# A change to a kernel

A Trainium2 kernel in raw Bass. Each change is traced through the code before it is run; then its result is given, and at the end why.

## The inputs

From the reference program:

~~~python
D_MODEL = 1024
BATCH = 1
SEQ = 512
DEPTH = 1
DEC_BATCH = 8
DEC_SEQ = 8
PAST_LEN = 4096
PAGE_SIZE = 128
N_META = 16
D_RNN = D_MODEL
RG_BLOCKS = 16
RG_BS = D_RNN // RG_BLOCKS
CONV_W = 4
RG_C = 8.0
GLA_HEADS = 4
GLA_DK = D_MODEL // 2 // GLA_HEADS
GLA_DV = D_MODEL // GLA_HEADS
GLA_RANK = 16
GLA_TAU = 16.0
GLA_CHUNK = 16
PEER_HEADS = 8
PEER_NKEYS = 128
PEER_EXPERTS = PEER_NKEYS * PEER_NKEYS
PEER_TOPK = 16
PEER_DQ = 256
PEER_BLOCK = 256
EPS = 1e-6
IN_SIZES = (D_RNN, D_RNN, GLA_HEADS * GLA_DK, GLA_HEADS * GLA_DK, GLA_HEADS * GLA_DV, GLA_HEADS * GLA_DV, GLA_RANK, D_MODEL, D_MODEL)
D_IN = D_RNN * 2 + GLA_HEADS * GLA_DK * 2 + GLA_HEADS * GLA_DV * 2 + GLA_RANK + D_MODEL * 2
kernel_name = 'hawk_gla_peer_hybrid_step'
F32 = jnp.float32
_drawn_inputs = setup_inputs
def setup_inputs(seed: int = 0) -> dict:
    key = jax.random.key(seed)
    ks = jax.random.split(key, 32)
    nrm = lambda i, shape, s: jax.random.normal(ks[i], shape, F32) * s
    u_lam = jax.random.uniform(ks[12], (DEPTH, D_RNN), F32, 0.9, 0.999)
    return {
        'x_prompt': nrm(0, (BATCH, SEQ, D_MODEL), 1.0),
        'x_sample': nrm(1, (DEC_BATCH, DEC_SEQ, D_MODEL), 1.0),
        'state_conv': nrm(2, (DEPTH, DEC_BATCH, CONV_W - 1, D_RNN), 1.0),
        'state_rglru': nrm(3, (DEPTH, DEC_BATCH, D_RNN), 0.5),
        'state_gla': nrm(4, (DEPTH, DEC_BATCH, GLA_HEADS, GLA_DK, GLA_DV), 0.3),
        'meta': nrm(5, (N_META, D_MODEL), 1.0),
        'norm1_g': 1.0 + nrm(6, (DEPTH, D_MODEL), 0.02),
        'w_in': nrm(7, (DEPTH, D_MODEL, D_IN), D_MODEL ** -0.5),
        'conv_w': nrm(8, (DEPTH, CONV_W, D_RNN), CONV_W ** -0.5),
        'conv_b': nrm(9, (DEPTH, D_RNN), 0.02),
        'rg_wa': nrm(10, (DEPTH, RG_BLOCKS, RG_BS, RG_BS), RG_BS ** -0.5),
        'rg_ba': nrm(11, (DEPTH, D_RNN), 0.02),
        'rg_wx': nrm(13, (DEPTH, RG_BLOCKS, RG_BS, RG_BS), RG_BS ** -0.5),
        'rg_bx': nrm(14, (DEPTH, D_RNN), 0.02),
        'rg_lam': jnp.log(u_lam) - jnp.log1p(-u_lam),
        'gla_wg': nrm(15, (DEPTH, GLA_RANK, GLA_HEADS * GLA_DK), GLA_RANK ** -0.5),
        'gla_bg': nrm(16, (DEPTH, GLA_HEADS * GLA_DK), 0.5),
        'gla_norm_g': 1.0 + nrm(17, (DEPTH, GLA_DV), 0.02),
        'w_pa': nrm(18, (DEPTH, D_RNN, D_MODEL), D_RNN ** -0.5),
        'w_pb': nrm(19, (DEPTH, GLA_HEADS * GLA_DV, D_MODEL), (GLA_HEADS * GLA_DV) ** -0.5),
        'w_out': nrm(20, (DEPTH, D_MODEL, D_MODEL), D_MODEL ** -0.5),
        'norm2_g': 1.0 + nrm(21, (DEPTH, D_MODEL), 0.02),
        'peer_wq': nrm(22, (DEPTH, D_MODEL, PEER_HEADS * PEER_DQ), D_MODEL ** -0.5),
        'peer_k1': nrm(23, (DEPTH, PEER_HEADS, PEER_NKEYS, PEER_DQ // 2), (PEER_DQ // 2) ** -0.5),
        'peer_k2': nrm(24, (DEPTH, PEER_HEADS, PEER_NKEYS, PEER_DQ // 2), (PEER_DQ // 2) ** -0.5),
        'peer_u': nrm(25, (DEPTH, PEER_EXPERTS, D_MODEL), D_MODEL ** -0.5),
        'peer_v': nrm(26, (DEPTH, PEER_EXPERTS, D_MODEL), PEER_HEADS ** -0.5),
        'normf_g': 1.0 + nrm(27, (D_MODEL,), 0.02),
    }
def setup_inputs(seed=0):
    import zlib
    import numpy as np
    out = dict(_drawn_inputs(seed))
    spreads = {}
    factors = {'rg_ba': 8.0, 'rg_bx': 7.768, 'gla_norm_g': 3.06, 'normf_g': 9.625, 'norm2_g': 2.903}
    for name, (base, spread) in spreads.items():
        noise = np.random.default_rng([zlib.crc32(name.encode()), seed]).standard_normal(out[name].shape)
        drawn = base * np.exp(spread * noise) if base else spread * noise
        out[name] = __import__('jax').numpy.asarray(drawn.astype(out[name].dtype))
    for name, factor in factors.items():
        out[name] = (out[name] * factor).astype(out[name].dtype)
    return out
~~~

## The kernel

This version passes the check below. Parts that the changes do not touch are left out, as marked.

~~~python
import numpy as np
import concourse.bass as bass
from concourse import mybir
from concourse.bass import ds
F32 = mybir.dt.float32
F32R = mybir.dt.float32r
U8 = mybir.dt.uint8
U32 = mybir.dt.uint32
ALU = mybir.AluOpType
ACT = mybir.ActivationFunctionType
AX = mybir.AxisListType.X
P = 128
D = 1024
KT = D // P
META, SEQ = 16, 512
NSEQ, DEC = 8, 8
TP = META + SEQ
T = TP + NSEQ * DEC
H2 = T // 2
TO = T - META
HO = TO // 2
OLAST = TO % P
EPS = 1e-6
HEADS, DK, DV, RANK = 4, 128, 256, 16
CT = (T + P - 1) // P
LAST = T - (CT - 1) * P
PREST = TP - (CT - 1) * P
# ... lines 28 to 30 left out
NGB = TO // GB
QT = 4
BQ = GB // QT
# ... lines 34 to 37 left out
N_Q, N_K, N_V, N_XA, N_ZA, N_R, N_GZ, N_PA, N_PB, N_OUT, N_WQ, N_U, N_D, N_END = (
# ... lines 39 to 42 left out
assert NGB == 2 * LOOP2 and TAIL == 4 and LOOP1 % 4 == 0
CONSTS = 16 * 8
def level_span(lv):
    hs = HALF[lv - 1]
    return (CT - 1) * P if hs > DEC else TP if hs == DEC else T
def level_tiles(lv):
    last = LAST if lv == 0 else level_span(lv) - (CT - 1) * P
# ... lines 50 to 60 left out
def build(nc, xT, trunk, up, down, cols, masks, ident, reset, segmask, iota, wgl, wg, gates, keys, conv0, h0,
          gla0, a_dram, g_dram, s_dram, yT, conv_out, h_out, gla_p, gla_s):
    def sem(name):
        return nc.semaphore(name).__enter__()
    base = 16512
    TB = KT * T * 4
    def at(name, shape, dt, off):
        return nc.alloc_sbuf_tensor_at(name, shape, dt, offset=base + off)
# ... lines 69 to 74 left out
    small = at("small", [P, 64], F32, o_const + 512)
# ... lines 76 to 78 left out
    rstd = at("rstd", [P, T], F32, o_const + 2560)
    o_x = o_const + 2560 + 2368
    x = at("x", [P, KT, T], F32, o_x)
    o_h = o_x + TB
    h_hi = at("h_hi", [P, KT, T], F32R, o_h)
    h_lo = at("h_lo", [P, KT, T], F32R, o_h + TB)
    r3 = o_h + 2 * TB
    r4 = r3 + TB
    r5 = r4 + CT * D * 4
    r6 = r5 + TB
    XPW = 3 + TP + NSEQ * (3 + DEC)
    r7 = r6 + KT * XPW * 4 + 32
    hn_raw = at("hn_raw", [P, KT, T], F32, r3)
    qk = at("qk", [P, KT, T], F32, r3)
    y_hi = at("y_hi", [P, KT, TO], F32R, r3)
    v_nat = at("v_nat", [P, CT, D], F32, r4)
    y_lo = at("y_lo", [P, KT, TO], F32R, r4)
    vT = at("vT", [P, KT, T], F32, r5)
    zed = [at(f"zed{i}", [P, HEADS, T], F32, r5 + i * TB // 2) for i in range(2)]
    o = at("o", [P, KT, T], F32, r5)
    hn2_raw = at("hn2_raw", [P, KT, T], F32, r6)
    xpad = at("xpad", [P, KT, XPW], F32, r6)
    g7 = r7
    attn = at("attn", [P, CT, HEADS, P], F32, g7)
# ... lines 103 to 109 stand in the diff
    k_seg = at("k_seg", [P, HEADS * DK], F32, g7 + 35072)
    end_cum = at("end_cum", [P, HEADS, 16], F32, g7 + 37120)
    segm = at("segm", [P, NSEQ], F32, o_const + 768)
    assert base + g7 + 37408 < 229368, g7
    wgl_sb = at("wgl_sb", [P, KT, RANK], F32, g7 + 19712)
    wg_sb = at("wg_sb", [RANK, HEADS * DK], F32, g7 + 20224)
    glT = at("glT", [RANK, T], F32, g7 + 22272)
    rst = at("rst", [P, T], F32, g7 + 24640)
# ... lines 118 to 142 stand in the diff
    scores = at("scores", [P, CT, 16, NK], F32, s3)
    oh2 = [at(f"oh2{i}", [P, QT, NK], F32R, s3 + 2048 * i) for i in range(RING)]
    oh1 = [at(f"oh1{i}", [P, QT, 2, NK], F32R, s3 + 8192 + 4096 * i) for i in range(RING)]
    row1 = [at(f"row1{i}", [P, QT, NK], F32, s3 + 45568 + 2048 * i) for i in range(RING)]
    gst = [at(f"gst{i}", [P, NK, GB], F32, s3 + 24576 + 8192 * i) for i in range(2)]
    g_hi = at("g_hi", [P, TO], F32R, s3 + 40960)
    g_lo = at("g_lo", [P, TO], F32, s3 + 40960 + 2304)
    s4 = s3 + 49152
    keys_sb = at("keys_sb", [P, PH, 2, NK], F32, s4)
    qh = [at(f"qh{i}", [P, 2, TO], F32, s4 + 8192 + 4736 * i) for i in range(2)]
    work = at("work", [P, 16, NK], F32, s4)
    cand = at("cand", [P, PH, TOPK, TOPK], F32, s4 + 8192)
    pick = at("pick", [P, PH, TOPK, TOPK], F32, s4 + 16384)
    ast = [at(f"ast{i}", [P, TO], F32, s4 + 24576 + 2368 * i) for i in range(4)]
    s5 = s4 + 24576 + 4 * 2368
    chosen = at("chosen", [P, CT, 3, P], F32, s5)
    chT = at("chT", [P, 3, TO], F32, s5 + 7680)
# ... lines 160 to 168 left out
    assert base + s6 + 6304 < 229368
    CB = E1G * TO * 4
    c_off = [o_h, o_h + CB] + [s3 + i * CB for i in range(5)] + [s5 + 7680 + 3 * TO * 4]
    place = ((7, 0), (5, 1), (3, 2), (4, 6))
    c_act, c_gate, c_hi, c_lo = (
        [at(f"{name}{i}", shape, dt, c_off[where[i]]) for i in range(2)] for name, shape, dt, where in (
            ("c_act", [P, E1G, TO], F32, place[0]), ("c_gate", [P, NGB, E1G, GB], F32, place[1]),
            ("c_hi", [P, E1G, TO], F32R, place[2]), ("c_lo", [P, E1G, TO], F32R, place[3])))
    assert 3 * CB >= 53760 and s3 + 4 * CB <= s4 + 24576 and s3 + 5 * CB <= c_off[7] and base + c_off[7] + CB < 229368
    assert base + o_h + 8 * TB + 2368 < 229368
    yraw = at("yraw", [P, KT, TO], F32, o_h)
    ps = nc.alloc_psum_tensor("ps", [P, 8, 512], F32)
    def pair(p):
        return ps[:, 2 * p:2 * p + 2, 0:H2]
    def opair(p):
        return ps[:, 2 * p:2 * p + 2, 0:HO]
    def halves(ap):
        return ap.rearrange("p (a b) -> p a b", a=2)
    def block(buf, m):
        return buf[:, ds(m, 1), :].rearrange("p o (a b) -> p (o a) b", a=2)
    def f(ap):
        return ap.bitcast(F32)
# ... lines 191 to 196 stand in the diff
    x_in = [sem(f"x_in{i}") for i in range(4)]
    sig_stored, zsa_in, sr_in, zsb_in = (sem(n) for n in ("sig_stored", "zsa_in", "sr_in", "zsb_in"))
    const_in = sem("const_in")
    rgw_in = sem("rgw_in")
    keys_in = sem("keys_in")
    raw_in = [sem(f"raw_in{i}") for i in range(4)]
    w_hi_done = sem("w_hi_done")
    w_split = sem("w_split")
    tile_done = sem("tile_done")
    pair_free = [sem(f"pair_free{i}") for i in range(2)]
    ones_set = sem("ones_set")
    masks_in = sem("masks_in")
    passed = sem("passed")
    sq_done, sq_used, ms_done, rms_done, nrm_done, hi_done, lo_done = (
        sem(n) for n in ("sq_done", "sq_used", "ms_done", "rms_done", "nrm_done", "hi_done", "lo_done"))
    dve_step, act_step = sem("dve_step"), sem("act_step")
    gl_done, gl_copied, z_done, z_read, lsig, cum_done = (
        sem(n) for n in ("gl_done", "gl_copied", "z_done", "z_read", "lsig", "cum_done"))
    vt_done, vt_copied = sem("vt_done"), sem("vt_copied")
    diff_done, exp_done, zed_done, zed_used, a_done, a_copied = (
        sem(n) for n in ("diff_done", "exp_done", "zed_done", "zed_used", "a_done", "a_copied"))
# ... lines 218 to 225 stand in the diff
        sem(n) for n in ("tap0", "conv_done", "gates_done", "ri_done", "ae_done", "w2_done", "sq2_done", "ya_done",
                         "yhi_done", "ylo_done"))
    states_done, mix_done, small_out = sem("states_done"), sem("mix_done"), sem("small_out")
    lam_abs, lam_exp = sem("lam_abs"), sem("lam_exp")
    sc_done, sc_copied = sem("sc_done"), sem("sc_copied")
    top_step, picked, gate_exp, chosen_done, ct_done, bank_read = (
        sem(n) for n in ("top_step", "picked", "gate_exp", "chosen_done", "ct_done", "bank_read"))
    a_stored = [sem(f"a_stored{i}") for i in range(4)]
    gparts_done, oh_done, ohg_done, g_mm, g_part, g_first = (
        sem(n) for n in ("gparts_done", "oh_done", "ohg_done", "g_mm", "g_part", "g_first"))
    g_stored = [sem(f"g_stored{i}") for i in range(2)]
    c_in = [sem(f"c_in{i}") for i in range(2)]
    c_raw, c_hi_done, c_lo_done = sem("c_raw"), sem("c_hi_done"), sem("c_lo_done")
    d_free = [sem(f"d_free{i}") for i in range(4)]
    y_done, y_out = sem("y_done"), sem("y_out")
    blk = nc.Block()
    with blk as b:
# ... lines 243 to 269 left out
        def _(pool):
            def split(j, n, free=True):
# ... lines 272 to 274 left out
                pool.sem_inc(passed, 1)
                nc.gpsimd.tensor_scalar(w_hi[j % 2][:, :, :], w_raw[j][:, :, :], 1.0, 1.0, ALU.mult, ALU.mult
# ... lines 277 to 286 left out
        def _(pe):
            def product(j, n, hi, lo, p, ready=None, every=False):
# ... lines 289 to 291 left out
                t0 = hi.shape[2] - 2 * w
                for k in range(KT):
                    if ready:
                        ready(k)
                    for part, (wt, act) in enumerate(((w_hi[s], hi), (w_hi[s], lo), (w_lo[s], hi))):
                        for a in range(2):
                            last = nc.tensor.matmul(
                                ps[:, 2 * p + a, 0:w], wt[:, k, :], act[:, k, t0 + a * w:t0 + (a + 1) * w],
# ... lines 300 to 306 left out
            def norm(r):
                pe.wait_ge(sq_used, KT * (r + 1))
                w = H2 if r == 0 else HO
                for a in range(2):
                    last = nc.tensor.matmul(ps[:, 4 + a, 0:w], ones[:, :], rstd[:, T - (2 - a) * w:T - (1 - a) * w],
# ... lines 312 to 315 left out
            def tile(n, act=(h_hi, h_lo)):
                pe.wait_ge(pair_free[n % 2], n // 2 + 1)
                product(n, n, *act, n % 2)
# ... lines 319 to 324 left out
            for a in range(2):
                for k in range(KT):
                    last = nc.tensor.matmul(ps[0:RANK, 4 + a, 0:H2], wgl_sb[:, k, :],
# ... lines 328 to 330 left out
            for h in range(HEADS):
                if h >= 2:
                    pe.wait_ge(z_read, 2 * (h - 1))
                for a in range(2):
                    last = nc.tensor.matmul(ps[:, 4 + 2 * (h % 2) + a, 0:H2], wg_sb[:, h * DK:(h + 1) * DK],
# ... lines 336 to 340 left out
            pe.wait_ge(z_read, 2 * HEADS)
            for c in range(CT):
                w = P if c < CT - 1 else LAST
                if c >= 2:
                    pe.wait_ge(vt_copied, c - 1)
                for m in range(KT):
                    last = nc.tensor.transpose(ps[0:w, 4 + 2 * (c % 2) + m // 4, (m % 4) * P:(m % 4 + 1) * P],
# ... lines 348 to 351 left out
            turn = 0
            for lv in range(8):
                tile(N_ZA + lv)
                if lv:
                    pe.wait_ge(zed_done, lv)
                for c, w in level_tiles(lv):
                    if turn >= 4:
                        pe.wait_ge(a_copied, turn - 3)
                    for h in range(HEADS):
                        z, zk = (qk, HEADS + h) if lv == 0 else (zed[lv % 2], h)
                        last = nc.tensor.matmul(ps[0:w, 4 + turn % 4, h * P:h * P + w], z[:, zk, c * P:c * P + w],
# ... lines 363 to 368 stand in the diff
                w, np_ = (P, P) if c < CT - 1 else (LAST, PREST)
                if c:
                    pe.wait_ge(s_done, 2 * c)
                for h in range(HEADS):
# ... lines 373 to 379 stand in the diff
                    h, d = g // 2, g % 2
                    b0 = 4 + g // 4
                    c0 = (g % 4) * P
                    last = nc.tensor.matmul(ps[:, b0, c0:c0 + w], v_nat[0:w, c, g * P:(g + 1) * P],
                                            attn[0:w, c, h, 0:w], start=True, stop=c == 0)
                    if c:
                        last = nc.tensor.matmul(ps[:, b0, c0:c0 + np_], st_p[:, h, d * P:(d + 1) * P],
                                                qk[:, h, c * P:c * P + np_], start=False, stop=True)
                last.then_inc(o_done, 1)
                pe.wait_ge(k_nat_done, c + 1)
                for hp in range(2):
                    for h in (2 * hp, 2 * hp + 1):
                        last = nc.tensor.matmul(ps[:, 7 - hp, (h % 2) * DV:(h % 2 + 1) * DV],
                                                k_nat[0:np_, h * DK:(h + 1) * DK],
                                                v_nat[0:np_, c, h * DV:(h + 1) * DV], start=True, stop=True)
# ... lines 395 to 408 stand in the diff
                pe.wait_ge(s_done, 2 * (CT + s))
                for hp in range(2):
                    for h in (2 * hp, 2 * hp + 1):
                        last = nc.tensor.matmul(ps[:, 7 - hp, (h % 2) * DV:(h % 2 + 1) * DV],
                                                k_seg[0:LAST, h * DK:(h + 1) * DK],
                                                v_nat[0:LAST, CT - 1, h * DV:(h + 1) * DV], start=True, stop=True)
                    last.then_inc(u_done, 1)
            pe.wait_ge(s_done, 2 * (CT + NSEQ))
            pe.wait_ge(o_norm, 1)
            pe.wait_ge(rgw_in, 16 * 3)
            for k in range(KT):
# ... lines 420 to 422 left out
                for g in range(2):
                    for a in range(2):
                        last = nc.tensor.matmul(ps[:, 4 + 2 * g + a, 0:H2], gate_w[:, g, k, :],
                                                xc[:, a * H2:(a + 1) * H2], start=True, stop=True)
# ... lines 427 to 430 left out
            for m in range(KT):
# ... lines 432 to 434 left out
                if m < HEADS:
# ... lines 436 to 438 left out
                    for d in range(2):
                        pe.wait_ge(osq_done, 2 * h + d + 1)
                        for a in range(2):
                            last = nc.tensor.matmul(ps[:, 4 + 2 * (h % 2) + a, 0:HO], ones[:, :],
# ... lines 443 to 449 left out
            with pe.Fori(0, PH // 2) as i:
                for j in range(4):
# ... lines 452 to 459 left out
                    for c in range(CT):
                        w = P if c < CT - 1 else OLAST
                        for side in range(2):
                            last = nc.tensor.matmul(
                                ps[0:w, 4 + c // 2, ((c % 2) * 2 + side) * P:((c % 2) * 2 + side + 1) * P],
# ... lines 465 to 471 left out
            for c in range(CT):
# ... lines 473 to 475 left out
                for q in range(3):
                    last = nc.tensor.transpose(ps[:, 4 + c % 4, q * P:q * P + w], chosen[0:w, c, q, :],
                                               idt[0:w, 0:w])
                last.then_inc(ct_done, 1)
            def gate_quad(q, n):
# ... lines 481 to 483 left out
                for t in range(QT):
                    last = nc.tensor.matmul(ps[:, 4 + 2 * (q % 2) + t // 2, (t % 2) * 2 * P:(t % 2 + 1) * 2 * P],
# ... lines 486 to 509 left out
        def _(act):
# ... lines 511 to 514 left out
            loads = ((col[:, :], cols), (idt[:, :], ident), (iot[:, :], iota), (lmask_in[:, :, :], masks),
                     (rst[:, :], reset), (segm[:, :], segmask), (wgl_sb[:, :, :], wgl), (wg_sb[:, :], wg))
            assert CONSTS == 16 * len(loads)
            for dst, src in loads:
                act.dma_start(dst, src).then_inc(const_in, 16)
            for p in range(2):
                act.sem_inc(pair_free[p], 1)
            for j in range(4):
                act.sem_inc(a_stored[j], 16)
            for j in range(2):
                act.sem_inc(g_stored[j], 16)
            epsc = small[:, 40:41]
            def norm(r, raw, split=True):
                t0 = META if r else 0
                for k in range(KT):
                    if r == 0:
                        act.wait_ge(x_in[k // 2], 16)
                    elif r == 1:
# ... lines 533 to 537 left out
                    A(sq[:, t0:], x[:, k, t0:], ACT.Square).then_inc(sq_done, 1)
                act.wait_ge(ms_done, r + 1)
                A(halves(rstd[:, t0:]), opair(2) if r else pair(2), ACT.Sqrt, bias=epsc, scale=1.0 / D
                  ).then_inc(rms_done, 1)
                if split:
                    for k in range(KT):
                        act.wait_ge(nrm_done, 8 * r + k + 1)
                        A(h_hi[:, k, t0:], raw[:, k, t0:], ACT.Copy).then_inc(hi_done, 1)
# ... lines 546 to 548 left out
            A(small[:, 16:24], small[:, 16:24], ACT.Exp, scale=-1.0).then_inc(lam_exp, 1)
            act.wait_ge(const_in, CONSTS)
            for h in range(HEADS):
# ... lines 552 to 554 left out
            act.wait_ge(z_read, 2 * HEADS)
            step(A(gtmp[:, :, :], gtmp[:, :, :], ACT.Exp, scale=-1.0), 1)
            A(gtmp[:, :, :], gtmp[:, :, :], ACT.Ln, bias=1.0).then_inc(lsig, 1)
            for n in range(8):
# ... lines 559 to 561 left out
                A(halves(qk[:, n, :]), pair(n % 2), ACT.Copy, scale=DK ** -0.5 if n < 4 else 1.0
# ... lines 563 to 568 left out
            def xa_tile(m):
                p = m % 2
                act.wait_ge(tile_done, N_XA + m + 1)
                A(xpad[:, m, 3:3 + H2], ps[:, 2 * p, 0:H2], ACT.Copy)
                A(xpad[:, m, 3 + H2:3 + TP], ps[:, 2 * p + 1, 0:TP - H2], ACT.Copy)
                A(xpad[:, m, 3 + TP:].rearrange("p (s c) -> p s c", s=NSEQ)[:, :, 3:],
                  ps[:, 2 * p + 1, TP - H2:H2].rearrange("p (s c) -> p s c", s=NSEQ), ACT.Copy
# ... lines 576 to 586 left out
            def to_dram(n, slot, func):
                act.wait_ge(tile_done, n + 1)
                if slot:
                    act.wait_ge(sig_stored, 16 * slot)
                A(halves(stg[:, :]), opair(n % 2), func).then_inc(pair_free[n % 2], 1)
                act.wait_ge(pair_free[n % 2], n // 2 + 2)
                act.dma_start(s_dram[slot, :, :], stg[:, :]).then_inc(sig_stored, 16)
            for m in range(KT):
                to_dram(N_ZA + m, m, ACT.Sigmoid)
                if 3 <= m + 2 <= 7:
                    level_exp(m + 2)
            act.wait_ge(a_done, TURNS)
            act.wait_ge(zed_done, 8)
# ... lines 600 to 645 stand in the diff
                    act.wait_ge(w2_done, 1 + 3 * k)
                A(halves(rr[:, :]), pair(2), ACT.Sigmoid, bias=c_("ba", k)).then_inc(ri_done, 1)
                A(halves(ii[:, :]), pair(3), ACT.Sigmoid, bias=c_("bx", k)).then_inc(ri_done, 1)
                act.wait_ge(ri_done, 2 * k + 2)
                A(aa[:, :], rr[:, :], ACT.Exp, scale=small[:, k:k + 1]).then_inc(ae_done, 1)
                A(rr[:, :], rr[:, :], ACT.Tanh, scale=small[:, 8 + k:9 + k]).then_inc(ae_done, 1)
                act.wait_ge(w2_done, 1 + 3 * k + 1)
                A(rr[:, :], rr[:, :], ACT.Sqrt).then_inc(sq2_done, 1)
                if k < KT - 1:
# ... lines 655 to 660 stand in the diff
                to_dram(n + 1, 2 * KT + k, ACT.Sigmoid)
            act.wait_ge(sig_stored, 16 * 3 * KT)
            def from_dram(dst, first, done):
                act.dma_start(dst[:, :, :], s_dram[first:first + KT, :, :].rearrange("k p t -> p k t")
                              ).then_inc(done, 16)
            act.wait_ge(tile_done, N_PA)
            from_dram(zsa, 0, zsa_in)
            act.wait_ge(ylo_done, KT)
            from_dram(sr, KT, sr_in)
            act.wait_ge(states_done, 1)
            act.dma_start(conv_out, cfin[:, :, :, :]).then_inc(small_out, 16)
            act.dma_start(h_out, hfin[:, :, :]).then_inc(small_out, 16)
            for h in range(HEADS):
# ... lines 674 to 678 left out
                if h:
                    act.wait_ge(o_norm, 1 + 2 * h)
                A(halves(rstd[:, META:]), opair(2 + h % 2), ACT.Sqrt, bias=epsc, scale=1.0 / DV).then_inc(orms_done, 1)
# ... lines 682 to 716 left out
            for c in range(CT):
                act.wait_ge(ct_done, c + 1)
                w = P if c < CT - 1 else OLAST
                A(chT[:, :, c * P:c * P + w], ps[:, 4 + c % 4, 0:3 * P].rearrange("p (q t) -> p q t", q=3)[:, :, 0:w],
# ... lines 721 to 751 left out
            act.sem_inc(c_in[0], 16)
# ... lines 753 to 786 left out
        def _(dve):
            V = nc.vector
            n_step = [0]
            def link(ins):
                n_step[0] += 1
                ins.then_inc(dve_step, 1)
                dve.wait_ge(dve_step, n_step[0])
            V.memset(small[:, 40:41], EPS)
            V.memset(ones[:, :], 1.0).then_inc(ones_set, 1)
            def squares(r, k):
                t0 = META if r else 0
                dve.wait_ge(sq_done, KT * r + k + 1)
                if k == 0:
                    V.tensor_copy(rstd[:, t0:], sq[:, t0:]).then_inc(sq_used, 1)
                    return
                dve.wait_ge(sq_used, KT * r + k)
                V.tensor_tensor(rstd[:, t0:], rstd[:, t0:], sq[:, t0:], ALU.add).then_inc(sq_used, 1)
            def norm(r, raw, g, split=True):
                dve.wait_ge(rms_done, r + 1)
                t0 = META if r else 0
                link(V.reciprocal(rstd[:, t0:], rstd[:, t0:]))
                for k in range(KT):
                    V.scalar_tensor_tensor(raw[:, k, t0 if split else 0:], x[:, k, t0:], c_(g, k), rstd[:, t0:],
                                           ALU.mult, ALU.mult
# ... lines 811 to 815 left out
            def lo(r, raw, k):
                dve.wait_ge(hi_done, 8 * r + k + 1)
                t0 = META if r else 0
                V.tensor_tensor(h_lo[:, k, t0:], raw[:, k, t0:], f(h_hi[:, k, t0:]), ALU.subtract
# ... lines 820 to 825 left out
            V.scalar_tensor_tensor(small[:, 16:24], lam, -1.0, lam, ALU.mult, ALU.max).then_inc(lam_abs, 1)
            norm(0, hn_raw, "norm1")
            dve.wait_ge(gl_done, 1)
            V.tensor_copy(halves(glT[:, :]), ps[0:RANK, 4:6, 0:H2]).then_inc(gl_copied, 1)
            dve.wait_ge(lsig, 1)
            link(V.scalar_tensor_tensor(gtmp[:, :, :].rearrange("p h t -> p (h t)"),
                                        cum[:, :, :].rearrange("p h t -> p (h t)"), 0.0,
                                        gtmp[:, :, :].rearrange("p h t -> p (h t)"), ALU.min, ALU.subtract))
            link(V.tensor_scalar(gtmp[:, :, :], gtmp[:, :, :], 1.0 / 16.0, None, ALU.mult))
            for h in range(HEADS):
                last = V.tensor_tensor_scan(cum[:, h, :], rst[:, :], gtmp[:, h, :], 0.0, ALU.mult, ALU.add)
            link(last)
            link(V.memset(attn[:, :, :, :], 0.0))
            V.memset(st_p[:, :, :], 0.0)
            for c in range(CT):
                w = P if c < CT - 1 else LAST
                dve.wait_ge(vt_done, c + 1)
                V.tensor_copy(v_nat[0:w, c, :].rearrange("p (a n) -> p a n", a=2),
                              ps[0:w, 4 + 2 * (c % 2):6 + 2 * (c % 2), :]).then_inc(vt_copied, 1)
            def level_views(buf, heads, lv):
# ... lines 846 to 848 left out
                if span == T:
# ... lines 850 to 855 left out
            all_h = slice(0, HEADS)
# ... lines 857 to 864 left out
            def mults(lv):
                dve.wait_ge(exp_done, lv)
                z = zed[lv % 2]
                for (z0, z1, _), (_, q1, _), (k0, _, _) in zip(
                        level_views(z, all_h, lv), level_views(qk, all_h, lv),
                        level_views(qk, slice(HEADS, 2 * HEADS), lv)):
                    V.tensor_tensor(z0, z0, k0, ALU.mult)
                    last = V.tensor_tensor(z1, z1, q1, ALU.mult)
                last.then_inc(zed_done, 1)
            turn = [0]
            def keep(lv):
                for c, w in level_tiles(lv):
                    dve.wait_ge(a_done, turn[0] + 1)
                    bank = ps[0:w, 4 + turn[0] % 4, :].rearrange("p (h t) -> p h t", h=HEADS)[:, :, 0:w]
                    V.copy_predicated(attn[0:w, c, :, 0:w],
                                      lmask[0:w, lv, 0:w].unsqueeze(1).to_broadcast([w, HEADS, w]), bank
# ... lines 881 to 896 left out
            for h in range(HEADS):
                V.tensor_copy(end_cum[:, h, 0:CT - 1], cum[:, h, 0:(CT - 1) * P].rearrange("p (c t) -> p c t", t=P)[:, :, P - 1])
                V.tensor_copy(end_cum[:, h, CT - 1:CT], cum[:, h, TP - 1:TP])
                last = V.tensor_copy(end_cum[:, h, CT:CT + NSEQ], cum[:, h, TP:].rearrange("p (s t) -> p s t", t=DEC)[:, :, DEC - 1])
            link(last)
            keep(7)
            for h in range(HEADS):
                for lo_, n, w, e in ((0, CT - 1, P, 0), ((CT - 1) * P, 1, PREST, CT - 1), (TP, NSEQ, DEC, CT)):
                    last = V.tensor_tensor(
                        zed[1][:, h, lo_:lo_ + n * w].rearrange("p (n t) -> p n t", t=w),
                        end_cum[:, h, e:e + n].unsqueeze(2).to_broadcast([P, n, w]),
# ... lines 908 to 910 left out
            V.tensor_tensor(qk[:, 0:HEADS, :], qk[:, 0:HEADS, :], zed[0][:, :, :], ALU.mult).then_inc(qe_done, 1)
            dve.wait_ge(qe_exp, 2)
            V.tensor_tensor(qk[:, HEADS:, :], qk[:, HEADS:, :], zed[1][:, :, :], ALU.mult).then_inc(qe_done, 1)
            dve.wait_ge(end_done, 1)
            for c in range(CT):
                for hp in range(2):
                    dve.wait_ge(u_done, 2 * c + hp + 1)
                    if c:
                        dve.wait_ge(o_done, c + 1)
                        dve.wait_ge(s_done, 2 * c + hp)
                    for h in (2 * hp, 2 * hp + 1):
# ... lines 922 to 946 stand in the diff
            link(V.reciprocal(zz, zz))
            link(V.tensor_tensor(zz, zz, e_, ALU.mult))
            link(V.tensor_tensor(z2, zz, zz, ALU.mult))
            link(V.memset(acc, 1.0 / 17))
            for q in (15, 13, 11, 9, 7, 5, 3, 1):
                link(V.tensor_tensor(acc, acc, z2, ALU.mult))
                link(V.tensor_scalar(acc, acc, 1.0 / q, None, ALU.add))
            link(V.tensor_tensor(acc, acc, zz, ALU.mult))
# ... lines 955 to 967 stand in the diff
                dve.wait_ge(tap0, 2 * k + 2)
                for tap in (2, 1, 0):
                    w = c_(f"cw{tap}", k)
                    a_ = V.scalar_tensor_tensor(xc[:, 0:TP], xpad[:, k, tap:tap + TP], w, xc[:, 0:TP],
                                                ALU.mult, ALU.add)
                    if tap == 0:
                        a_.then_inc(conv_done, 1)
                    b_ = V.scalar_tensor_tensor(cs, xs[:, :, tap:tap + DEC], w, cs, ALU.mult, ALU.add)
# ... lines 976 to 982 stand in the diff
                link(V.tensor_tensor(ii[:, :], ii[:, :], xc[:, :], ALU.mult))
                dve.wait_ge(ae_done, 2 * k + 2)
                if k:
                    dve.wait_ge(ya_done, k)
                link(V.tensor_tensor(hh[:, :], aa[:, :], aa[:, :], ALU.mult))
                link(V.scalar_tensor_tensor(rr[:, :], hh[:, :], 1.0, rr[:, :], ALU.add, ALU.mult))
                V.tensor_scalar(rr[:, :], rr[:, :], 2.0 ** -100, None, ALU.max).then_inc(w2_done, 1)
                as_ = aa[:, TP:].rearrange("p (s c) -> p s c", s=NSEQ)[:, :, 0]
                us_ = ii[:, TP:].rearrange("p (s c) -> p s c", s=NSEQ)[:, :, 0]
                link(V.tensor_tensor(h0sb[:, k, :], h0sb[:, k, :], as_, ALU.mult))
                dve.wait_ge(sq2_done, k + 1)
                link(V.tensor_tensor(ii[:, :], ii[:, :], rr[:, :], ALU.mult))
                link(V.tensor_tensor(us_, us_, h0sb[:, k, :], ALU.add))
                link(V.memset(as_, 0.0))
                V.tensor_tensor_scan(hh[:, :], aa[:, :], ii[:, :], 0.0, ALU.mult, ALU.add).then_inc(w2_done, 1)
                if k < KT - 1:
                    taps(k + 1)
                dve.wait_ge(w2_done, 1 + 3 * k + 2)
                V.tensor_copy(hfin[:, k, 0:1], hh[:, TP - 1:TP])
                V.tensor_copy(hfin[:, k, 1:], hh[:, TP:].rearrange("p (s c) -> p s c", s=NSEQ)[:, :, DEC - 1]
                              ).then_inc(w2_done, 1)
                dve.wait_ge(pair_free[0], (N_GZ + 2 * k) // 2 + 2)
                V.tensor_tensor(ga[:, k, :], ga[:, k, :], hh[:, META:], ALU.mult).then_inc(ya_done, 1)
                dve.wait_ge(yhi_done, k + 1)
                V.tensor_tensor(y_lo[:, k, :], ga[:, k, :], f(y_hi[:, k, :]), ALU.subtract).then_inc(ylo_done, 1)
            dve.wait_ge(w2_done, 1 + 3 * KT)
            dve.sem_inc(states_done, 1)
            dve.wait_ge(zsa_in, 16)
            for m in range(KT):
                n = N_PA + m
                dve.wait_ge(tile_done, n + 1)
                V.tensor_tensor(halves(mix[:, m, :]), opair(n % 2), halves(zsa[:, m, :]), ALU.mult
# ... lines 1015 to 1017 left out
                if m <= HEADS:
                    h = m - 1
                    dve.wait_ge(orms_done, h + 1)
                    link(V.reciprocal(rstd[:, META:], rstd[:, META:]))
                    for d in range(2):
                        oh = o[:, 2 * h + d, META:]
                        V.scalar_tensor_tensor(oh, oh, c_("gng", d), rstd[:, META:],
                                               ALU.mult, ALU.mult).then_inc(o_norm, 1)
                    dve.wait_ge(o_norm, 1 + 2 * (h + 1))
                    dve.wait_ge(sr_in, 16)
                    for k in (2 * h, 2 * h + 1):
                        V.tensor_tensor(o[:, k, META:], o[:, k, META:], sr[:, k, :], ALU.mult).then_inc(ya_done, 1)
                if m >= HEADS:
                    for k in (2 * (m - HEADS), 2 * (m - HEADS) + 1):
# ... lines 1032 to 1035 left out
            for m in range(KT):
                n = N_PB + m
                dve.wait_ge(tile_done, n + 1)
                V.tensor_tensor(halves(prod), opair(n % 2), halves(zsb[:, m, :]), ALU.mult
                                ).then_inc(pair_free[n % 2], 1)
                dve.wait_ge(pair_free[n % 2], n // 2 + 2)
                V.tensor_tensor(mix[:, m, :], mix[:, m, :], prod, ALU.add).then_inc(mix_done, 1)
                dve.wait_ge(yhi_done, 2 * KT + m + 1)
                V.tensor_tensor(y_lo[:, m, :], mix[:, m, :], f(y_hi[:, m, :]), ALU.subtract).then_inc(ylo_done, 1)
            for m in range(KT):
                n = N_OUT + m
                dve.wait_ge(tile_done, n + 1)
                V.tensor_tensor(halves(x[:, m, META:]), halves(x[:, m, META:]), opair(m % 2), ALU.add
# ... lines 1049 to 1056 left out
            with dve.Fori(0, PH) as i:
                dve.wait_ge(sc_done, i + 1)
                for part in range(3):
                    nt = 2 if part < 2 else 1
                    w = P if part < 2 else OLAST
                    V.tensor_copy(
                        scores[0:w, 2 * part:2 * part + nt, ds(i * 2, 2), :],
                        ps[0:w, 4 + part, 0:nt * 2 * P].rearrange("p (c s k) -> p c s k", c=nt, s=2)
# ... lines 1065 to 1068 left out
            with dve.Fori(0, CT) as i:
                n_top = [0]
                def then(ins):
# ... lines 1072 to 1074 left out
                    dve.sem_inc(passed, 1)
# ... lines 1076 to 1117 left out
            dve.sem_inc(picked, 1)
# ... lines 1119 to 1141 left out
            def gather_gates(q, n, blkno):
                dve.wait_ge(g_part, n + 1)
                gates_, parts = quad_views(q)
                t0 = QT * (q % BQ)
                V.tensor_tensor(c_gate[0][:, ds(blkno, 1), :, t0:t0 + QT].rearrange("p o e t -> p (o t) e"),
                                gates_[:, :, 0:E1G], parts[:, :, 0, 0:E1G], ALU.add).then_inc(g_first, 1)
                dve.wait_ge(g_first, n + 1)
                V.tensor_tensor(gates_, gates_, parts[:, :, 0, :], ALU.add).then_inc(bank_read, 1)
# ... lines 1150 to 1159 left out
            def prepare(gg, g):
                dve.wait_ge(c_in[gg], (g - gg) * 16 + 32)
                for k in range(E1G + 1):
                    if k < E1G:
                        a3 = c_act[gg][:, k, :].rearrange("p (b t) -> p b t", t=GB)
                        V.tensor_tensor(a3, a3, c_gate[gg][:, :, k, :], ALU.mult).then_inc(c_raw, 1)
# ... lines 1166 to 1175 left out
            for p in range(2):
                dve.wait_ge(pair_free[p], N_D // 2 + 1)
                dve.sem_inc(d_free[p], 1)
            dve.wait_ge(bank_read, CT + BQ * NGB)
            for p in range(2, 4):
                dve.sem_inc(d_free[p], 1)
# ... lines 1182 to 1198 left out
def kernel(**inputs):
# ... lines 1200 to 1207 left out
    xa, ga, q, k, v, r, gl, za, zb = (win[:, offs[i]:offs[i + 1]] for i in range(9))
# ... lines 1209 to 1226 left out
    gates = np.zeros((P, 2, KT, P), f4)
# ... lines 1228 to 1261 left out
~~~

## The check

Each version is built for the chip and then run in the instruction-level simulator with its race detector on. The run must end, and the outputs must be finite and agree with the reference within bounds. A version can fail by a data race, a semaphore race, a deadlock, NaN or inf, wrong values, a read of memory that it has not written, or a refusal by the build. The simulator fills memory that was never written with NaN and refuses most reads of bytes that still belong to an earlier tile.

## Change 1, to the kernel above

~~~diff
--- before.py
+++ after.py
@@ -103,7 +103,9 @@
     gtmp = at("gtmp", [P, HEADS, T], F32, g7)
     cum = at("cum", [P, HEADS, T], F32, g7 + 10240)
     st_p = at("st_p", [P, HEADS, DV], F32, g7 + 19712)
-    st_s = [at(f"st_s{i}", [P, HEADS, DV], F32, g7 + 23808 + 4096 * i) for i in range(2)]
+    SB = 4
+    st_s = [at(f"st_s{i}", [P, HEADS, DV], F32, (g7 + 23808, g7 + 27904, r3 + TB // 2, r3 + TB // 2 + 4096)[i])
+            for i in range(SB)]
     lmask_in = at("lmask_in", [P, 8, P], F32, r5)
     lmask = at("lmask", [P, 8, P], U8, g7 + 32000)
     k_nat = at("k_nat", [P, HEADS * DK], F32, g7 + 33024)
@@ -118,25 +120,26 @@
     sq = at("sq", [P, T], F32, o_h + 8 * TB)
     stg = at("stg", [P, TO], F32, g7 + 37408)
     assert base + g7 + 37408 + 2368 < 229368
-    ga = at("ga", [P, KT, TO], F32, r7)
+    ga = at("ga", [P, KT, TO], F32, r7 + 18432)
     sr = at("sr", [P, KT, TO], F32, r7)
     zsb = at("zsb", [P, KT, TO], F32, r7)
     mix = at("mix", [P, KT, TO], F32, o_h)
     zsa = at("zsa", [P, KT, TO], F32, o_h + TB)
     y2_hi = at("y2_hi", [P, KT, TO], F32R, r6)
     t7 = r7 + TB
-    xc = at("xc", [P, T], F32, t7)
-    rr = at("rr", [P, T], F32, t7 + 2368)
-    ii = at("ii", [P, T], F32, t7 + 2 * 2368)
-    aa = at("aa", [P, T], F32, t7 + 3 * 2368)
+    xc = at("xc", [P, T], F32, r7)
+    rr = at("rr", [P, T], F32, r7 + 2368)
+    ii = at("ii", [P, T], F32, r7 + 2 * 2368)
+    aa = at("aa", [P, T], F32, r7 + 3 * 2368)
     y2_lo = at("y2_lo", [P, KT, TO], F32R, t7)
     sq_o = at("sq_o", [P, 2, TO], F32, r6)
-    c0sb = at("c0sb", [P, KT, NSEQ, 3], F32, t7 + 9472)
-    gate_w = at("gate_w", [P, 2, KT, P], F32, t7 + 10240)
-    h0sb = at("h0sb", [P, KT, NSEQ], F32, r4 + TB)
+    c0sb = at("c0sb", [P, KT, NSEQ, 3], F32, r7 + 9472)
+    gate_w = at("gate_w", [P, 2, KT, P], F32, r7 + 10240)
+    h0sb = at("h0sb", [P, KT, NSEQ], F32, g7 + 39776)
+    assert base + g7 + 39776 + 256 < 229368
     hfin = at("hfin", [P, KT, 1 + NSEQ], F32, r4 + TB + 256)
     cfin = at("cfin", [P, KT, 1 + NSEQ, 3], F32, r4 + TB + 544)
-    assert t7 + 18432 <= g7 + 37408 and TB + 544 + 864 <= CT * D * 4
+    assert t7 + 18432 <= g7 + 37408 and TO * KT * 4 == 18432 and TB + 544 + 864 <= CT * D * 4
     hh = rstd
     prod = rstd[:, META:]
     s3 = r3
@@ -191,6 +194,8 @@
     def quad_views(q):
         place_ = gst[q // BQ][:, :, QT * (q % BQ):QT * (q % BQ + 1)].rearrange("p e t -> p t e")
         return place_, ps[:, 4 + 2 * (q % 2):6 + 2 * (q % 2), :].rearrange("p a (t s e) -> p (a t) s e", s=2, e=NK)
+    R_FIRST, R_AT, R_BY = 2, (0, 1, 2, 3), (0, 3)
+    assert R_FIRST + len(R_AT) + len(R_BY) == KT
     def c_(name, k=0):
         j = COLS[name] + k
         return col[:, j:j + 1]
@@ -218,8 +223,8 @@
     end_done, qe_exp, qe_done, kT_done, k_nat_done, o_done, o_copied, u_done, s_done, kseg_done, si_done = (
         sem(n) for n in ("end_done", "qe_exp", "qe_done", "kT_done", "k_nat_done", "o_done", "o_copied", "u_done",
                          "s_done", "kseg_done", "si_done"))
-    gla_in = [sem(f"gla_in{i}") for i in range(2)]
-    gla_out = [sem(f"gla_out{i}") for i in range(2)]
+    gla_in = [sem(f"gla_in{i}") for i in range(SB)]
+    gla_out = [sem(f"gla_out{i}") for i in range(SB)]
     glap_out = sem("glap_out")
     osq_done, osq_used, orms_done, o_norm = (sem(n) for n in ("osq_done", "osq_used", "orms_done", "o_norm"))
     tap0, conv_done, gates_done, ri_done, ae_done, w2_done, sq2_done, ya_done, yhi_done, ylo_done = (
@@ -363,6 +368,8 @@
                                                 z[:, h, c * P:c * P + w], start=True, stop=True)
                     last.then_inc(a_done, 1)
                     turn += 1
+            for n in range(R_FIRST):
+                tile(N_R + n)
             pe.wait_ge(a_copied, turn)
             pe.wait_ge(qe_done, 2)
             for c in range(CT):
@@ -373,7 +380,8 @@
                     last = nc.tensor.transpose(ps[0:w, 6, h * P:(h + 1) * P], qk[:, HEADS + h, c * P:c * P + w],
                                                idt[:, :])
                 last.then_inc(kT_done, 1)
-                tile(N_R + c)
+                if c in R_AT:
+                    tile(N_R + R_FIRST + R_AT.index(c))
                 if c:
                     pe.wait_ge(o_copied, c)
                 for g in range(2 * HEADS):
@@ -395,14 +403,14 @@
                     last.then_inc(u_done, 1)
             pe.wait_ge(o_copied, CT)
             for s in range(NSEQ):
-                if s % 2 == 0 and CT + s // 2 < KT:
-                    tile(N_R + CT + s // 2)
-                pe.wait_ge(gla_in[s % 2], 16 * (s // 2 + 1))
+                if s in R_BY:
+                    tile(N_R + KT - len(R_BY) + R_BY.index(s))
+                pe.wait_ge(gla_in[s % SB], 16 * (s // SB + 1))
                 for g in range(2 * HEADS):
                     h, d = g // 2, g % 2
                     t0 = TP + s * DEC
                     last = nc.tensor.matmul(ps[:, 4, g * 64 + s * DEC:g * 64 + (s + 1) * DEC],
-                                            st_s[s % 2][:, h, d * P:(d + 1) * P], qk[:, h, t0:t0 + DEC],
+                                            st_s[s % SB][:, h, d * P:(d + 1) * P], qk[:, h, t0:t0 + DEC],
                                             start=True, stop=True)
                 last.then_inc(si_done, 1)
                 pe.wait_ge(kseg_done, s + 1)
@@ -600,46 +608,54 @@
             A(zed[0][:, :, :], cum[:, :, :], ACT.Exp).then_inc(qe_exp, 1)
             A(zed[1][:, :, :], zed[1][:, :, :], ACT.Exp).then_inc(qe_exp, 1)
             A(end_cum[:, :, 0:CT + NSEQ], end_cum[:, :, 0:CT + NSEQ], ACT.Exp).then_inc(end_done, 1)
+            def state_in(s):
+                act.dma_start(st_s[s % SB][:, :, :], gla0[s].rearrange("h k v -> k h v")
+                              ).then_inc(gla_in[s % SB], 16)
             for s in range(2):
-                act.dma_start(st_s[s][:, :, :], gla0[s].rearrange("h k v -> k h v")).then_inc(gla_in[s], 16)
+                state_in(s)
+            for n in range(R_FIRST):
+                to_dram(N_R + n, KT + n, ACT.Silu)
             for c in range(CT):
                 w = P if c < CT - 1 else LAST
                 act.wait_ge(kT_done, c + 1)
                 if c:
                     act.wait_ge(u_done, 2 * c)
                 A(k_nat[0:w, :], ps[0:w, 6, :], ACT.Copy).then_inc(k_nat_done, 1)
-                to_dram(N_R + c, KT + c, ACT.Silu)
+                if c == CT - 1:
+                    for s in range(2, SB):
+                        state_in(s)
+                if c in R_AT:
+                    n = R_FIRST + R_AT.index(c)
+                    to_dram(N_R + n, KT + n, ACT.Silu)
                 act.wait_ge(o_done, c + 1)
                 if c == 0:
                     act.wait_ge(qe_done, 2)
                 A(o[:, :, c * P:c * P + w],
                   ps[:, 4:6, :].rearrange("p a (g t) -> p (a g) t", g=4)[:, :, 0:w], ACT.Copy).then_inc(o_copied, 1)
-            for s in range(NSEQ):
-                if s % 2 == 0 and CT + s // 2 < KT:
-                    to_dram(N_R + CT + s // 2, KT + CT + s // 2, ACT.Silu)
-                act.wait_ge(s_done, 2 * (CT + s + 1))
-                act.dma_start(gla_s[s].rearrange("h k v -> k h v"), st_s[s % 2][:, :, :]
-                              ).then_inc(gla_out[s % 2], 16)
-                if s + 2 < NSEQ:
-                    act.wait_ge(gla_out[s % 2], 16 * (s // 2 + 1))
-                    act.dma_start(st_s[s % 2][:, :, :], gla0[s + 2].rearrange("h k v -> k h v")
-                                  ).then_inc(gla_in[s % 2], 16)
-            act.dma_start(gla_p.rearrange("h k v -> k h v"), st_p[:, :, :]).then_inc(glap_out, 16)
-            act.wait_ge(glap_out, 16)
-            for i in range(2):
-                act.wait_ge(gla_out[i], 16 * (NSEQ // 2))
-            act.dma_start(gate_w[:, :, :, :], gates).then_inc(rgw_in, 16)
             act.dma_start(c0sb[:, :, :, :], conv0).then_inc(rgw_in, 16)
             act.dma_start(h0sb[:, :, :], h0).then_inc(rgw_in, 16)
-            act.wait_ge(rgw_in, 16 * 3)
-            act.wait_ge(w2_done, 1)
+            act.dma_start(gate_w[:, :, :, :], gates).then_inc(rgw_in, 16)
             def first_tap(k):
                 A(xc[:, 0:TP], xpad[:, k, 3:3 + TP], ACT.Identity, bias=c_("cb", k), scale=c_("cw3", k)
                   ).then_inc(tap0, 1)
                 A(xc[:, TP:].rearrange("p (s c) -> p s c", s=NSEQ),
                   xpad[:, k, 3 + TP:].rearrange("p (s c) -> p s c", s=NSEQ)[:, :, 3:],
                   ACT.Identity, bias=c_("cb", k), scale=c_("cw3", k)).then_inc(tap0, 1)
-            first_tap(0)
+            for s in range(NSEQ):
+                if s in R_BY:
+                    n = KT - len(R_BY) + R_BY.index(s)
+                    to_dram(N_R + n, KT + n, ACT.Silu)
+                act.wait_ge(s_done, 2 * (CT + s + 1))
+                act.dma_start(gla_s[s].rearrange("h k v -> k h v"), st_s[s % SB][:, :, :]
+                              ).then_inc(gla_out[s % SB], 16)
+                if s == 0:
+                    act.dma_start(gla_p.rearrange("h k v -> k h v"), st_p[:, :, :]).then_inc(glap_out, 16)
+                elif s - 1 + SB < NSEQ:
+                    act.wait_ge(gla_out[(s - 1) % SB], 16 * ((s - 1) // SB + 1))
+                    state_in(s - 1 + SB)
+                if s == NSEQ - 2:
+                    act.wait_ge(w2_done, 1)
+                    first_tap(0)
             for k in range(KT):
                 act.wait_ge(gates_done, k + 1)
                 if k:
@@ -655,6 +671,10 @@
                     first_tap(k + 1)
                 n = N_GZ + 2 * k
                 act.wait_ge(tile_done, n + 1)
+                if k == 0:
+                    act.wait_ge(glap_out, 16)
+                    for i in range(SB):
+                        act.wait_ge(gla_out[i], 16 * (NSEQ // SB))
                 A(halves(ga[:, k, :]), opair(0), ACT.Gelu).then_inc(pair_free[0], 1)
                 act.wait_ge(ya_done, k + 1)
                 A(y_hi[:, k, :], ga[:, k, :], ACT.Copy).then_inc(yhi_done, 1)
@@ -922,25 +942,6 @@
                         last = V.scalar_tensor_tensor(st_p[:, h, :], st_p[:, h, :], end_cum[:, h, c:c + 1],
                                                       ps[:, 7 - hp, (h % 2) * DV:(h % 2 + 1) * DV], ALU.mult, ALU.add)
                     last.then_inc(s_done, 1)
-            for s in range(NSEQ):
-                if s:
-                    dve.wait_ge(u_done, 2 * (CT + s))
-                else:
-                    dve.wait_ge(k_nat_done, CT)
-                V.tensor_scalar(k_seg[0:LAST, :], k_nat[0:LAST, :], segm[0:LAST, s:s + 1], None, ALU.mult
-                                ).then_inc(kseg_done, 1)
-                dve.wait_ge(si_done, s + 1)
-                for hp in range(2):
-                    dve.wait_ge(u_done, 2 * (CT + s) + hp + 1)
-                    for h in (2 * hp, 2 * hp + 1):
-                        last = V.scalar_tensor_tensor(st_s[s % 2][:, h, :], st_s[s % 2][:, h, :],
-                                                      end_cum[:, h, CT + s:CT + s + 1],
-                                                      ps[:, 7 - hp, (h % 2) * DV:(h % 2 + 1) * DV], ALU.mult, ALU.add)
-                    last.then_inc(s_done, 1)
-            dve.wait_ge(o_copied, CT)
-            V.tensor_tensor(o[:, :, TP:], o[:, :, TP:], ps[:, 4, :].rearrange("p (g t) -> p g t", t=NSEQ * DEC),
-                            ALU.add).then_inc(o_norm, 1)
-            dve.wait_ge(rgw_in, 16 * 3)
             dve.wait_ge(lam_exp, 1)
             e_, zz, z2, acc, rate = (small[:, 8 * q:8 * q + 8] for q in (2, 3, 4, 6, 0))
             link(V.tensor_scalar(zz, e_, 2.0, None, ALU.add))
@@ -955,13 +956,13 @@
             link(V.tensor_scalar(zz, lam, -1.0, 0.0, ALU.mult, ALU.max))
             link(V.scalar_tensor_tensor(acc, acc, 2.0, zz, ALU.mult, ALU.add))
             link(V.tensor_scalar(rate, acc, -8.0, None, ALU.mult))
-            V.tensor_scalar(small[:, 8:16], acc, 8.0, None, ALU.mult).then_inc(w2_done, 1)
-            V.memset(xpad[:, :, 0:3], 0.0)
-            link(V.tensor_copy(xpad[:, :, 3 + TP:].rearrange("p k (s c) -> p k s c", s=NSEQ)[:, :, :, 0:3],
-                               c0sb[:, :, :, :]))
-            V.tensor_copy(cfin[:, :, 0, :], xpad[:, :, TP:TP + 3])
-            link(V.tensor_copy(cfin[:, :, 1:, :],
-                               xpad[:, :, 3 + TP:].rearrange("p k (s c) -> p k s c", s=NSEQ)[:, :, :, DEC:]))
+            link(V.tensor_scalar(small[:, 8:16], acc, 8.0, None, ALU.mult))
+            def conv_inputs():
+                dve.wait_ge(rgw_in, 16 * 3)
+                V.memset(xpad[:, :, 0:3], 0.0)
+                link(V.tensor_copy(xpad[:, :, 3 + TP:].rearrange("p k (s c) -> p k s c", s=NSEQ)[:, :, :, 0:3],
+                                   c0sb[:, :, :, :]))
+                dve.sem_inc(w2_done, 1)
             def taps(k):
                 xs = xpad[:, k, 3 + TP:].rearrange("p (s c) -> p s c", s=NSEQ)
                 cs = xc[:, TP:].rearrange("p (s c) -> p s c", s=NSEQ)
@@ -976,7 +977,30 @@
                     if tap:
                         link(b_)
                 b_.then_inc(conv_done, 1)
+            for s in range(NSEQ):
+                if s:
+                    dve.wait_ge(u_done, 2 * (CT + s))
+                else:
+                    dve.wait_ge(k_nat_done, CT)
+                if s == NSEQ - 2:
+                    conv_inputs()
+                V.tensor_scalar(k_seg[0:LAST, :], k_nat[0:LAST, :], segm[0:LAST, s:s + 1], None, ALU.mult
+                                ).then_inc(kseg_done, 1)
+                dve.wait_ge(si_done, s + 1)
+                for hp in range(2):
+                    dve.wait_ge(u_done, 2 * (CT + s) + hp + 1)
+                    for h in (2 * hp, 2 * hp + 1):
+                        last = V.scalar_tensor_tensor(st_s[s % SB][:, h, :], st_s[s % SB][:, h, :],
+                                                      end_cum[:, h, CT + s:CT + s + 1],
+                                                      ps[:, 7 - hp, (h % 2) * DV:(h % 2 + 1) * DV], ALU.mult, ALU.add)
+                    last.then_inc(s_done, 1)
+            dve.wait_ge(o_copied, CT)
+            V.tensor_tensor(o[:, :, TP:], o[:, :, TP:], ps[:, 4, :].rearrange("p (g t) -> p g t", t=NSEQ * DEC),
+                            ALU.add).then_inc(o_norm, 1)
             taps(0)
+            V.tensor_copy(cfin[:, :, 0, :], xpad[:, :, TP:TP + 3])
+            link(V.tensor_copy(cfin[:, :, 1:, :],
+                               xpad[:, :, 3 + TP:].rearrange("p k (s c) -> p k s c", s=NSEQ)[:, :, :, DEC:]))
             for k in range(KT):
                 dve.wait_ge(ri_done, 2 * k + 2)
                 dve.wait_ge(conv_done, 2 * k + 2)
~~~

### Trace

1. Hunks in order.
- `st_s`: 2 to 4 slots, the new two at `r3 + TB // 2` and 4096 above.
- `ga` moves to r7+18432; `xc/rr/ii/aa/c0sb/gate_w` move to r7..r7+18432; `h0sb` moves to g7+39776.
- New `R_FIRST`, `R_AT`, `R_BY` with an assert.
- `gla_in/gla_out`: 4 semaphores each.
- PE: two R tiles before the chunk loop, four inside, two in the sample loop; slots `s % SB`.
- ACT: the same R order, `state_in`, earlier constant loads, stores without a drain, `first_tap(0)` at s=6, and the drain at k==0.
- DVE: sample loop moved below the rate arithmetic, `conv_inputs` at s=6, `cfin` copies after `taps(0)`.

2. Numbers. T=592, TO=576, TB=18944, CT=5, LAST=80, PREST=16. Relative to o_h: r3=37888, r4=56832, r5=77312, r6=96256 and, with XPW=619, r7=g7=116096. `ga` takes 18432 bytes, r7+18432..36864. `gate_w` takes 8192, r7+10240..18432. `aa` ends at 9472 and `c0sb` (768 bytes) at 10240. The moved set is disjoint within itself.

3. Space. o_h = o_const+23872, so the top is 16512+o_const+23872+116096+39776+256 = 196512+o_const. The limit 229368 needs o_const < 32856. The definition of `o_const` is left out. Four raw, two hi and two lo weight slots of 4096 bytes would give 32768 and a top of 229280, 88 bytes under. That layout is inferred, so a small doubt remains. The other assert gives 18944+18432=37376 <= 37408, and TO*KT*4 = 18432 holds.

4. Do slots 2 and 3 destroy live data? They span r3+9472..17664, the K half of `qk` (heads 4..7). Its last printed reader is the transpose of `qk[:, HEADS + h, ...]`, signalled by kT_done. ACT at c=4 passes `act.wait_ge(kT_done, c + 1)`, value 5, before `state_in(2)` and `state_in(3)`. Later state products read `qk[:, h, ...]` with h<4, below r3+9472. DVE's write of the K half precedes qe_done 2, which PE waits for. No live byte is hit.

5. Slot rotation. PE waits `gla_in[s % SB]` for 16 at s=0..3 and 32 at s=4..7. ACT issues 0,1 early and 2,3 at c=4. At s=1 it waits `gla_out[0]` for 16 and loads state 4; at s=2, `gla_out[1]`, state 5; at s=4, `gla_out[3]`, state 7; at s=5, 5-1+4=8 stops it. Can a load overrun readers? The store of s-1 followed s_done 2*(CT+s), and DVE passed `si_done` before updating, so PE's reads and DVE's writes are over. Each semaphore has one DMA in flight: the second load follows PE's first wait, and the second store (s=4 for slot 0) follows the wait for 16 at s=1. The Trainium skill's DMA page warns about sharing a semaphore between DMAs in flight; here they do not overlap.

6. Undrained stores. Stores of states 4..7 and `st_p` may run into the gate phase. Who overwrites their sources? `ga` covers slots 0 and 1 and `st_p` (g7+19712..32000); `y_hi` covers slots 2 and 3. Both are first written after `act.wait_ge(glap_out, 16)` and `gla_out[i]` for 16*2=32. Each slot has exactly two stores, so 32 is reachable. `first_tap(0)`, `rr`, `ii` and `aa` stay within r7..9472, clear of all sources. The `st_p` store at s==0 follows s_done 12, beyond its final update at 10.

7. R tile order. PE: 0,1; then 2,3,4,5 at c=0..3; 6 at s=0; 7 at s=3. ACT: the same, with slots KT+n, so `sig_stored` waits for 16*8..16*15 rise one by one. Deadlock? Tile N_R needs N_ZA+6 released, which ACT does before waiting on TURNS. TURNS completes with the level matmuls already issued before that tile, and DVE's `keep` does not need ACT's R work in the printed code. At c=0, tile N_R+2 needs N_R's release, done before ACT's chunk loop. At s=3, ACT has passed s_done 16 for s=2, while PE issues tile 7 before its s=3 work; its pair was freed by tile 5. The order closes without a cycle. Tiles use banks 0..3; the attention work still being read is in 4..7.

8. Early constant loads. `c0sb` and later `xc` land in `attn` (g7..10240); `gate_w` lands in `cum` (10240..19712). ACT has waited o_done 5, so attn matmuls are finished. `cum` is read by the ACT Exp into zed[0] and by DVE; qe_done 2, waited by ACT at c=0, follows both. `h0sb` at g7+39776 starts exactly after the 2368 bytes reserved for `stg`, and `sq` ends at o_h+153920, below h0sb at o_h+155872.

9. w2_done. Formerly the write of small[:, 8:16] incremented it; now it is linked, and `dve.sem_inc(w2_done, 1)` follows. Can the sequencer increment fire before the data? The PSUM page of the Trainium skill warns that such increments are no completion signal by themselves. Here `link` waits on dve_step, attached to the xpad copy, the last of the preceding instructions, and VectorE is strict FIFO; the rate writes were linked too. The count is still 1, so the later waits 1+3k, 1+3k+1 and 1+3k+2 keep their meaning.

10. Cross-engine order at s=6. DVE enters after u_done 22, waits rgw_in 48 (three DMAs issued before ACT's sample loop), writes the xpad pads, and increments. It then processes s=6 without ACT's s=6 iteration. ACT waits s_done 24 for s=6, issues the store, then passes w2_done 1 and writes `xc`. DVE then needs state 7, loaded by ACT in its iteration 4. No cycle. `xc` has no remaining attn reader, by o_done 5.

11. `cfin` after `taps(0)`: taps read xpad and write xc, so the source is unchanged. `cfin` is r4+19488..20352 and `hfin` r4+19200..19488, inside v_nat chunk 4, which PE reads through s=7. DVE has passed u_done 26 before either write. `states_done` still comes after both. The old h0sb hole goes to no other small buffer.

12. Later overlays. `sr` now covers xc..gate_w. Its load waits ylo_done 8; ACT has also passed gates_done 8, so PE's gate_w and xc reads are finished, and DVE's reads precede y_lo in FIFO order. `y2_lo` at r7+18944 now overlaps `ga`; the lines writing it are left out, but they sit in the mix loop, where DVE waits `sr_in`, whose load ACT issues after ylo_done 8, so DVE's last `ga` read is covered, and ACT's last `ga` read is covered by yhi_done 8. `ga` also overlaps k_nat and part of k_seg (35072..36864). k_seg's reader finished by u_done 26, which s_done 26 carries to ACT; DVE's k_nat reads precede that too. `lmask` was finished with before the chunks.

13. Forecast. Nothing printed gives a hang, race or overwrite. The riskiest new access is the load of states 2 and 3 over the K half of `qk`, closed by the kT_done 5 wait; next is `ga` over pending stores, closed by the k==0 drain. The residual doubt is the tight SBUF top, which depends on the unseen `o_const`. A pass is expected.

Verdict before the run: it passes the check (chance of passing: 86 in 100).

### Result

The version passed the check.

## Why change 1 passed

A near version read memory that it had not written, or went out of bounds:

~~~text
RuntimeError: Attempt to read data for sbuf tensor v_nat_69 (id: 26) accessed memory that's potentially conflicting with
  - cfin_113 (line 68, 
~~~

From that version to this one:

~~~diff
--- before.py
+++ after.py
@@ -963,7 +963,4 @@
                 link(V.tensor_copy(xpad[:, :, 3 + TP:].rearrange("p k (s c) -> p k s c", s=NSEQ)[:, :, :, 0:3],
                                    c0sb[:, :, :, :]))
-                V.tensor_copy(cfin[:, :, 0, :], xpad[:, :, TP:TP + 3])
-                link(V.tensor_copy(cfin[:, :, 1:, :],
-                                   xpad[:, :, 3 + TP:].rearrange("p k (s c) -> p k s c", s=NSEQ)[:, :, :, DEC:]))
                 dve.sem_inc(w2_done, 1)
             def taps(k):
@@ -1002,4 +999,7 @@
                             ALU.add).then_inc(o_norm, 1)
             taps(0)
+            V.tensor_copy(cfin[:, :, 0, :], xpad[:, :, TP:TP + 3])
+            link(V.tensor_copy(cfin[:, :, 1:, :],
+                               xpad[:, :, 3 + TP:].rearrange("p k (s c) -> p k s c", s=NSEQ)[:, :, :, DEC:]))
             for k in range(KT):
                 dve.wait_ge(ri_done, 2 * k + 2)
~~~

It could most easily have broken at `cfin`. `cfin` lies at r4+19488..20352. Chunk 4 of `v_nat` spans r4+16384..20480, and head 3's columns are the last 1024 bytes, r4+19456..20480. In each of the eight sample steps PE reads them through `v_nat[0:LAST, CT - 1, h * DV:(h + 1) * DV]`.

In the near version the two `cfin` copies stood in `conv_inputs()`, called at `if s == NSEQ - 2`, before `k_seg` for s=6 was released. The state products of s=6 and s=7 still had to read those bytes. The message says so: a read of `v_nat_69` meets memory that conflicts with `cfin_113`.

Here the copies follow the sample loop and `taps(0)`. By then DVE has passed `dve.wait_ge(u_done, 2 * (CT + s) + hp + 1)` at s=7, hp=1, value 26, which counts PE's last `v_nat` product. The late position loses nothing: `taps(0)` reads `xpad` and writes `xc`, and `states_done`, which gates the `conv_out` store, still comes later.

The deciding rule, that bytes of one tensor may not be reused while another's reads are due, comes from the message and the offsets in the code. The loads over the K half of `qk` hold by `act.wait_ge(kT_done, c + 1)`, value 5.

On a chip. No chip run of this version is shown, and a pass in the simulator leaves that open.

The trace in hindsight. The forecast was right. Step 11 decided it: it placed `cfin` inside chunk 4 of `v_nat` and closed the overlap with u_done 26. The near version's message confirms that this was a live hazard. 

Step 3 rested on a guess at the left-out `o_const`; the pass settles that the kernel fits, not the guessed margin of 88 bytes. Step 7 leaned on left-out lines for most of DVE's `keep` calls, and step 12 for the writers of `y2_lo`; the simulator reported neither a hang nor a race. Step 13 ranked the loads over `qk` and the writes of `ga` as riskiest, and left out the `cfin` overlap that broke the near version.

To carry over. When work is hoisted into an earlier loop trip, compare the byte range of every buffer it writes with tensors that the remaining trips still read, including small outputs placed inside a larger tensor. Find the wait that counts the last such read.
